# A change to a kernel

A Trainium2 kernel in Tile. Each change is traced through the code before it is run; then its result is given, and at the end why.

## The inputs

From the reference program:

~~~python
D_MODEL = 2048
BATCH = 1
SEQ = 256
DEPTH = 1
DEC_BATCH = 8
DEC_SEQ = 8
PAST_LEN = 2048
PAGE_SIZE = 128
D_A = D_MODEL
D_B = D_MODEL
CONV_A_WIDTH = 3
CONV_B_WIDTH = 31
D_FF = ((8 * D_MODEL // 3 + 255) // 256) * 256
RMS_EPS = 1e-6
LN_EPS = 1e-5
IN_SPLITS = [D_A, 2 * D_A, 3 * D_A, 3 * D_A + D_B, 3 * D_A + 2 * D_B, 3 * D_A + 2 * D_B + D_MODEL]
N_IN = 3 * D_A + 2 * D_B + 2 * D_MODEL
kernel_name = "hybrid_shortconv_conformerconv_decode_step"
_drawn_inputs = setup_inputs
def setup_inputs(seed: int = 0) -> dict:
    key = jax.random.key(seed)
    ks = jax.random.split(key, 20)
    f32 = jnp.float32
    nrm = lambda k, shape, scale: jax.random.normal(k, shape, f32) * scale
    return {
        "x_prompt": nrm(ks[0], (BATCH, SEQ, D_MODEL), 1.0),
        "x_sample": nrm(ks[1], (DEC_BATCH, DEC_SEQ, D_MODEL), 1.0),
        "state_conv_a": nrm(ks[2], (DEPTH, DEC_BATCH, CONV_A_WIDTH - 1, D_A), 0.5),
        "state_conv_b": nrm(ks[3], (DEPTH, DEC_BATCH, CONV_B_WIDTH - 1, D_B), 0.5),
        "norm_mix_g": 1.0 + nrm(ks[4], (DEPTH, D_MODEL), 0.02),
        "w_in": nrm(ks[5], (DEPTH, D_MODEL, N_IN), D_MODEL ** -0.5),
        "conv_a_w": nrm(ks[6], (DEPTH, CONV_A_WIDTH, D_A), CONV_A_WIDTH ** -0.5),
        "w_out_a": nrm(ks[7], (DEPTH, D_A, D_MODEL), D_A ** -0.5),
        "conv_b_w": nrm(ks[8], (DEPTH, CONV_B_WIDTH, D_B), CONV_B_WIDTH ** -0.5),
        "conv_b_bias": nrm(ks[9], (DEPTH, D_B), 0.02),
        "ln_b_g": 1.0 + nrm(ks[10], (DEPTH, D_B), 0.02),
        "ln_b_b": nrm(ks[11], (DEPTH, D_B), 0.02),
        "w_out_b": nrm(ks[12], (DEPTH, D_B, D_MODEL), D_B ** -0.5),
        "w_o": nrm(ks[13], (DEPTH, D_MODEL, D_MODEL), D_MODEL ** -0.5),
        "norm_ffn_g": 1.0 + nrm(ks[14], (DEPTH, D_MODEL), 0.02),
        "w_gate": nrm(ks[15], (DEPTH, D_MODEL, D_FF), D_MODEL ** -0.5),
        "w_up": nrm(ks[16], (DEPTH, D_MODEL, D_FF), D_MODEL ** -0.5),
        "w_down": nrm(ks[17], (DEPTH, D_FF, D_MODEL), D_FF ** -0.5),
        "final_norm_g": 1.0 + nrm(ks[18], (D_MODEL,), 0.02),
    }
def setup_inputs(seed=0):
    import zlib
    import numpy as np
    out = dict(_drawn_inputs(seed))
    spreads = {}
    factors = {'conv_b_bias': 4.284,
     'ln_b_g': 7.909,
     'ln_b_b': 8.0,
     'norm_ffn_g': 4.273,
     'final_norm_g': 2.845}
    for name, (base, spread) in spreads.items():
        noise = np.random.default_rng([zlib.crc32(name.encode()), seed]).standard_normal(out[name].shape)
        drawn = base * np.exp(spread * noise) if base else spread * noise
        out[name] = __import__('jax').numpy.asarray(drawn.astype(out[name].dtype))
    for name, factor in factors.items():
        out[name] = (out[name] * factor).astype(out[name].dtype)
    return out
~~~

## The kernel

This version passes the check below. Parts that the changes do not touch are left out, as marked.

~~~python
from contextlib import ExitStack
import concourse.bass as bass
import concourse.tile as tile
from concourse import mybir
from concourse.masks import make_identity
from concourse._compat import with_exitstack
F32 = mybir.dt.float32
F32R = mybir.dt.float32r
I32 = mybir.dt.int32
AF = mybir.ActivationFunctionType
ALU = mybir.AluOpType
PSUM = bass.MemoryType.PSUM
P = 128
D = 2048
NC = D // P
T = 320
TP = 256
SB, SS = 8, 8
TS = SB * SS
WA, WB = 3, 31
DFF = 5632
NF = DFF // P
RMS_EPS = 1e-6
LN_EPS = 1e-5
KP = 4
NB = 256
RAW_BUFS = 5
SPL_BUFS = 3
SLOTS = 100
DMA_AHEAD = 4
SPL_AHEAD = 2
@with_exitstack
def trunk_kernel(ctx: ExitStack, tc: tile.TileContext, a):
    nc = tc.nc
    ve, ac, te = nc.vector, nc.scalar, nc.tensor
    const = ctx.enter_context(tc.tile_pool(name="const", bufs=1))
    io = ctx.enter_context(tc.tile_pool(name="io", bufs=1))
    wp = ctx.enter_context(tc.tile_pool(name="wp", bufs=SPL_BUFS))
    cp = ctx.enter_context(tc.tile_pool(name="cp", bufs=SLOTS))
    sm = ctx.enter_context(tc.tile_pool(name="sm", bufs=1))
    ps_acc = ctx.enter_context(tc.tile_pool(name="ps_acc", bufs=6, space=PSUM))
    ps_t = ctx.enter_context(tc.tile_pool(name="ps_t", bufs=2, space=PSUM))
    uid = [0]
    def nm(s):
        uid[0] += 1
        return f"{s}_{uid[0]}"
    def slot(s, dt=F32, shape=(P, T)):
        return cp.tile(list(shape), dt, tag="c", name=nm(s))
    def pst(s, shape=(P, 512)):
        return ps_t.tile(list(shape), F32, tag="t", name=nm(s))
    HT = T // 2
    blk = [(0, P), (HT, P), (P, TS)]
    def alt(t):
        return t.rearrange("p (a b) -> p b a", a=2)
    def seq2(t):
        return t.rearrange("p (b a) -> p b a", a=2)
    def smp(t):
        return t.rearrange("p (a b) -> p a b", a=2)[:, :, P:HT]
    def two(t):
        return t.rearrange("p (a b) -> p a b", a=2)
    HD = D // 2
    sp, aq = nc.sync, nc.scalar
    xc = [None] * NC
    opened = [[None] * KP for _ in range(3)]
    W = T + 3 * NB
    lead = const.tile([P, NC + T], F32, name="lead")
    opening = io.tile([P, 2 * D], F32, tag="pair", name="opening")
    xone = io.tile([P, D], F32, tag="one", name="xone")
    gmix, xc[0] = lead[:, 0:NC], lead[:, NC : NC + T]
    for m in range(3):
        opened[m][0] = opening[:, m * NB : (m + 1) * NB]
    sp.dma_start(out=lead, in_=a["op0"])
    aq.dma_start(out=opening[:, 0:P], in_=a["op1"][:, 0:P])
    sp.dma_start(out=opening[:, P : 2 * NB], in_=a["op1"][:, P : 2 * NB])
    warmed = aq.dma_start(out=opened[2][0], in_=a["op1"][:, 2 * NB :]).ins
    for k in range(1, KP):
        o = opening[:, 3 * NB + (k - 1) * W : 3 * NB + k * W]
        for w0, w1 in ((0, T + NB), (T + NB, W)) if k == 1 else ((0, W),):
            sp.dma_start(out=o[:, w0:w1], in_=a["op2"][k - 1][:, w0:w1])
        xc[k] = o[:, 0:T]
        for m in range(3):
            opened[m][k] = o[:, T + m * NB : T + (m + 1) * NB]
    def load_x(c, n=1):
        if c < 10:
            o = xone[:, (c - 4) * T : (c + n - 4) * T]
            for i in range(n):
                xc[c + i] = o[:, i * T : (i + 1) * T]
        else:
            o = xc[c] = slot("xc")
        sp.dma_start(out=o, in_=a["xs"][:, c * T : (c + n) * T])
    idle = nc.const_aps.tensor(0.0, (P, 1), F32).bitcast(F32R)
    o = pst("spin")
    for _ in range(12):
        first = te.matmul(
            o[:, :T], idle.broadcast_to((P, P)), idle.broadcast_to((P, T)), start=True, stop=True, skip_group_check=True
        ).ins
    ident = const.tile([P, P], F32, name="ident")
    make_identity(nc, ident)
    ones = const.tile([P, P], F32, name="ones")
    nc.gpsimd.memset(ones, 1.0)
    ones_r = const.tile([P, P], F32R, name="ones_r")
    nc.gpsimd.memset(ones_r.bitcast(F32), 1.0)
    warm = const.tile([P, 1], F32, name="warm")
    prm = const.tile([P, 5 * P], F32, name="prm")
    def load_params():
        with tc.issue_after(last_load[0].ins):
            nc.sync.dma_start(out=prm[:, 0:624], in_=a["prm"])
    def col(i):
        return prm[:, i : i + 1]
    g_mix = lambda c: gmix[:, c : c + 1]
    g_fin = lambda c: col(c)
    g_ffn = lambda c: col(16 + c)
    b_cb = lambda c: col(32 + c)
    g_ln = lambda c: col(48 + c)
    b_ln = lambda c: col(64 + c)
    w_ca = lambda j, c: col(80 + j * 16 + c)
    w_cb = lambda j, c: col(128 + j * 16 + c)
    pieces = []
    units = []
    def unit(w, n0, k0, nk, acts, post, nj=2):
        u = {"post": post, "acts": acts, "nk": nk, "nj": nj, "pieces": []}
        for k in range(0, nk, KP):
            q = {"w": w, "n0": n0, "k0": k0 + k, "ka": k, "n": min(KP, nk - k), "nb": nj * P}
            u["pieces"].append(len(pieces))
            pieces.append(q)
        units.append(u)
    def group(specs):
        us = []
        for w, n0, acts, post in specs:
            us.append({"post": post, "acts": acts, "nk": NC, "nj": 2, "pieces": []})
            units.append(us[-1])
        for k in range(0, NC, KP):
            for u, (w, n0, _, _) in zip(us, specs):
                u["pieces"].append(len(pieces))
                pieces.append({"w": w, "n0": n0, "k0": k, "ka": k, "n": KP, "nb": NB})
        return us
    nload = [0]
    after_load = {}
    last_load = [None]
    nsplit = [0]
    def load_part(i, k, k1, eng):
        q = pieces[i]
        if "raw" not in q:
            q["raw"] = wp.tile([P, KP, NB], F32, tag="raw", bufs=RAW_BUFS, name=nm("raw"))
        last_load[0] = eng.dma_start(
            out=q["raw"][:, k:k1, :], in_=q["w"][q["n0"] // NB, :, q["k0"] + k : q["k0"] + k1, :]
        )
        return last_load[0].ins
    def load_to(i):
        while nload[0] <= min(i, len(pieces) - 1):
            load_part(nload[0], 0, pieces[nload[0]]["n"], sp)
            if nload[0] in after_load:
                after_load[nload[0]]()
            nload[0] += 1
    def split_to(i):
        while nsplit[0] <= min(i, len(pieces) - 1):
# ... lines 157 to 160 left out
            if "apart" in q:
                q["hi"] = [slot("wh", F32R)[:, :NB] for _ in range(n)]
                q["lo"] = [slot("wl", F32R)[:, :NB] for _ in range(n)]
                for k in range(n):
                    last_split["ac"] = ac.copy(out=q["hi"][k], in_=q["raw"][:, k, :]).ins
                    last_split["ve"] = ve.tensor_tensor(
                        out=q["lo"][k], in0=q["raw"][:, k, :], in1=q["hi"][k].bitcast(F32), op=ALU.subtract
# ... lines 168 to 170 left out
            h = wp.tile([P, KP, NB], F32R, tag="whi", name=nm("whi"))
            l = wp.tile([P, KP, NB], F32R, tag="wlo", name=nm("wlo"))
# ... lines 173 to 177 left out
    def split(q, k0, k1):
        last_split["ac"] = hi_part(q, k0, k1)
        last_split["ve"] = lo_part(q, k0, k1)
    def hi_part(q, k0, k1):
        ks = slice(k0, k1)
        return ac.copy(out=q["hi"][:, ks, :], in_=q["raw"][:, ks, :]).ins
    def lo_part(q, k0, k1):
        ks = slice(k0, k1)
        return ve.tensor_tensor(
            out=q["lo"][:, ks, :], in0=q["raw"][:, ks, :], in1=q["hi"][:, ks, :].bitcast(F32), op=ALU.subtract
        ).ins
    late = []
    def flush_late():
        for f in late:
            f()
        late.clear()
    bg = []
    credit = [0.0]
    def pump(us):
        credit[0] = min(credit[0], 0.0) + us
        while bg and credit[0] > 0:
            c, f = bg.pop(0)
            f()
            credit[0] -= c
    def drain():
        pump(1e9)
        credit[0] = 0.0
    def begin(u):
        acc = [ps_acc.tile([P, 512], F32, tag="acc", name=nm("acc")) for _ in range(u["nj"])]
# ... lines 207 to 209 left out
        def prod(q, k, j, which=None):
            kk = q["ka"] + k
            wh = q["hi"][:, k, j * P : (j + 1) * P]
            wl = q["lo"][:, k, j * P : (j + 1) * P]
            o = acc[j][:, :T]
            if which in (None, 0):
                last = te.matmul(o, wh, hi_(kk), start=(kk == 0), stop=False)
            if which in (None, 1):
                last = te.matmul(o, wh, lo_(kk), start=False, stop=False)
            if which in (None, 2):
                last = te.matmul(o, wl, hi_(kk), start=False, stop=(kk == nk - 1))
            return last.ins
        return acc, prod
    last_mm = [first]
    def run_group(us, at):
        on = [begin(u) for u in us]
        for k in range(KP):
            u0 = [pieces[u["pieces"][0]] for u in us]
            if k == 0:
# ... lines 229 to 231 left out
                for m in range(3):
                    at(0, m, k)
            else:
                turns = [(m, j, None) for m in range(3) for j in range(2)]
            for m, j, f in turns:
# ... lines 237 to 257 left out
    def run(u, budget, pre=None, ahead=SPL_AHEAD, more=0):
        acc, prod = begin(u)
# ... lines 260 to 271 left out
        if more:
            split_to(u["pieces"][-1] + ahead + more)
            with tc.issue_after(last_split["ac"]), tc.issue_after(last_split["ve"]):
                u["post"](acc)
        else:
            u["post"](acc)
    def hilo(val, s, halved=False):
        ho, vi = (lambda t: t, lambda t: t) if halved else (alt, seq2)
        h = slot(s + "h", F32R)
        l = slot(s + "l", F32R)
        ac.copy(out=ho(h), in_=vi(val))
        ve.tensor_tensor(out=ho(l), in0=vi(val), in1=ho(h.bitcast(F32)), op=ALU.subtract)
        return h, l
    def rsqrt(v, y, t, shape):
        s = tuple(slice(0, x) for x in shape)
        vv, yy, tt = v[s], y[s], t[s]
        ve.tensor_scalar(out=tt.bitcast(I32), in0=vv.bitcast(I32), scalar1=1, scalar2=None, op0=ALU.logical_shift_right)
        ve.tensor_scalar(
            out=yy.bitcast(I32), in0=tt.bitcast(I32), scalar1=-1.0, scalar2=float(0x5F3759DF), op0=ALU.mult, op1=ALU.add
        )
        for _ in range(3):
            ve.tensor_tensor(out=tt, in0=yy, in1=vv, op=ALU.mult)
            ve.scalar_tensor_tensor(out=tt, in0=tt, scalar=-0.5, in1=yy, op0=ALU.mult, op1=ALU.mult)
            ve.scalar_tensor_tensor(out=yy, in0=tt, scalar=1.5, in1=yy, op0=ALU.add, op1=ALU.mult)
    def halves(v):
        ac.copy(out=s_hi, in_=v)
        ve.tensor_tensor(out=s_lo, in0=v, in1=s_hi.bitcast(F32), op=ALU.subtract)
    def sums(p, halved=False):
        f = alt if halved else lambda t: t
        te.matmul(p[:, :T], ones_r, f(s_hi), start=True, stop=False)
        return te.matmul(p[:, :T], ones_r, f(s_lo), start=False, stop=True).ins
    def csum(dst, src, c):
        if c == 0:
            return ve.tensor_copy(out=dst, in_=src).ins
        return ve.tensor_tensor(out=dst, in0=dst, in1=src, op=ALU.add).ins
    rst = sm.tile([P, 3], F32, name="rst")
    rtmp = sm.tile([P, 3], F32, name="rtmp")
    rb = sm.tile([P, T], F32, name="rb")
    s_hi = sm.tile([P, T], F32R, name="s_hi")
    s_lo = sm.tile([P, T], F32R, name="s_lo")
    lnacc = sm.tile([P, T], F32, name="lnacc")
    lnv = sm.tile([P, T], F32, name="lnv")
    lnr = sm.tile([P, T], F32, name="lnr")
    lnt = sm.tile([P, T], F32, name="lnt")
# ... lines 316 to 318 left out
    def x_chunk(c):
        r_hi[c] = slot("rh", F32R)
        r_lo[c] = slot("rl", F32R)
        if c < 2:
            x_last["ve"] = ve.tensor_scalar(out=r_hi[c], in0=xc[c], scalar1=g_mix(c), scalar2=None, op0=ALU.mult).ins
        else:
            x_last["ac"] = ac.activation(out=r_hi[c], in_=xc[c], func=AF.Copy, scale=g_mix(c)).ins
        x_last["ve"] = ve.scalar_tensor_tensor(
            out=r_lo[c], in0=xc[c], scalar=g_mix(c), in1=r_hi[c].bitcast(F32), op0=ALU.mult, op1=ALU.subtract
        ).ins
    def x_square(c):
        q = slot("sq")
        x_last["ac"] = ac.activation(out=q, in_=xc[c], func=AF.Square).ins
        x_last["ve"] = csum(lnacc, q, c)
    def x_factor():
        p = pst("rps")
        halves(lnacc)
        with tc.issue_after(last_mm[0]):
            last_mm[0] = sums(p, True)
        ve.tensor_scalar(out=lnv, in0=p[:, :T], scalar1=1.0 / D, scalar2=RMS_EPS, op0=ALU.mult, op1=ALU.add)
        ac.activation(out=lnr, in_=lnv, func=AF.Sqrt)
        ac.activation(out=warm, in_=lnr[:, 0:1], func=AF.Sigmoid)
        ve.reciprocal(out=rb, in_=lnr)
        ve.tensor_tensor(out=lnt, in0=lnv, in1=rb, op=ALU.mult)
        ve.scalar_tensor_tensor(out=lnt, in0=lnt, scalar=-0.5, in1=rb, op0=ALU.mult, op1=ALU.mult)
        ve.scalar_tensor_tensor(out=rb, in0=lnt, scalar=1.5, in1=rb, op0=ALU.add, op1=ALU.mult)
    rbh = []
    def x_norm(c):
        if c == 0:
            rbh.append(slot("rbh"))
            ve.tensor_copy(out=alt(rbh[0]), in_=seq2(rb))
        hr = slot("hr")
        ve.scalar_tensor_tensor(out=hr, in0=xc[c], scalar=g_mix(c), in1=rbh[0], op0=ALU.mult, op1=ALU.mult)
        h_hi[c], h_lo[c] = hilo(hr, "h", True)
    acts_r = lambda: (r_hi, r_lo)
    acts_h = lambda: (h_hi, h_lo)
    win_ = [None]
    ex = [None] * NC
    def load_states(b):
        for c in (2 * b, 2 * b + 1):
            ex[c] = slot("ext", shape=(P, SB, WB - 1))
            with tc.issue_after(last_load[0].ins):
                nc.sync.dma_start(out=ex[c], in_=a["sb"][c])
    def states_through():
        with tc.issue_after(last_load[0].ins):
            nc.sync.dma_start(out=a["nb_old"], in_=a["state_conv_b"][0, :, SS : WB - 1, :])
    w_in = a["w_in"]
    O_B, O_C, O_V, O_GA, O_GB, O_SA, O_SB = (i * D for i in range(7))
    cb = [None] * NC
    sg = {}
    def conv_b_tasks(c, up):
        tasks = []
        win = []
        def first():
            if win_[0] is None:
                win_[0] = io.tile([P, 2, D], F32, tag="pair", name=nm("win"))
# ... lines 375 to 378 left out
            for i in range(5):
                g0 = 4 - i
                g1 = T // SS if i == 4 else TP // SS
                last = ac.copy(out=w[:, g0:g1, 8 * i : 8 * i + 8], in_=ub[:, 0 : g1 - g0, :]).ins
            with tc.issue_after(last):
                ac.copy(out=w[:, TP // SS :, 2:32], in_=ex[c])
            cb[c] = slot("cb")
            ac.activation(out=cb[c], in_=up, func=AF.Identity, scale=w_cb(WB - 1, c), bias=b_cb(c))
        def tap(j):
            o = cb[c].rearrange("p (g t) -> p g t", t=SS)
            ve.scalar_tensor_tensor(out=o, in0=win[0][:, :, j + 2 : j + 10], scalar=w_cb(j, c), in1=o, op0=ALU.mult, op1=ALU.add)
# ... lines 390 to 394 left out
    def post_gb(b, raw):
        def f(acc):
# ... lines 397 to 400 left out
            for j in range(2):
                s = slot("sg")
                if raw:
                    ve.tensor_tensor(out=s, in0=acc[j][:, :T], in1=rb, op=ALU.mult)
                    ac.activation(out=s, in_=s, func=AF.Sigmoid)
                else:
                    ac.activation(out=s, in_=acc[j][:, :T], func=AF.Sigmoid)
                sg[2 * b + j] = s
        return f
    def post_ga(b, raw):
        def f(acc):
            for j in range(2):
                c = 2 * b + j
                up = slot("up")
                ve.tensor_tensor(out=up, in0=acc[j][:, :T], in1=sg.pop(c), op=ALU.mult)
                if raw:
                    ve.tensor_tensor(out=up, in0=up, in1=rb, op=ALU.mult)
                nc.sync.dma_start(out=a["nb_new"][c], in_=up[:, TP - (WB - 1) : T])
                bg.extend(conv_b_tasks(c, up))
        return f
# ... lines 421 to 425 left out
    SR = SB * (WA - 1)
    def load_state_a():
        sta[0] = slot("sta", shape=(P, NC * SR))
        with tc.issue_after(last_load[0].ins):
            nc.sync.dma_start(out=sta[0], in_=a["sa"])
    def post_c(b):
        def f(acc):
            for j in range(2):
                s = slot("cs")
                ac.copy(out=s, in_=acc[j][:, :T])
                csb[2 * b + j] = s
        return f
    def post_v(b):
        def f(acc):
            for j in range(2):
                c = 2 * b + j
                cvp = slot("cvp")
                cve = slot("cve", shape=(P, SB, WA - 1 + SS))
                ac.copy(out=cve[:, :, 0 : WA - 1], in_=sta[0][:, c * SR : (c + 1) * SR].rearrange("p (b j) -> p b j", b=SB))
                ve.tensor_tensor(out=cvp, in0=acc[j][:, :T], in1=csb.pop(c), op=ALU.mult)
                ac.copy(out=cve[:, :, WA - 1 :], in_=cvp[:, TP:T].rearrange("p (b t) -> p b t", b=SB))
                if c == 0:
                    cvl[0] = slot("cvl", shape=(P, NC, 2 * (SB + 1)))
                ac.copy(
                    out=cvl[0][:, c].rearrange("p (i t) -> p i t", t=2),
                    in_=cvp[:, TP - SS : T].rearrange("p (i t) -> p i t", t=SS)[:, :, SS - 2 :],
                )
                if c == NC - 1:
                    nc.sync.dma_start(out=a["na"], in_=cvl[0])
                o = slot("ca")
                os_ = o[:, TP:T].rearrange("p (b t) -> p b t", b=SB)
                ac.activation(out=o, in_=cvp, func=AF.Copy, scale=w_ca(2, c))
                for t in (1, 0):
                    s_ = WA - 1 - t
# ... lines 460 to 464 left out
    def post_b(b):
        def f(acc):
            for j in range(2):
                c = 2 * b + j
                v = slot("av")
                ve.tensor_tensor(out=v, in0=acc[j][:, :T], in1=cva.pop(c), op=ALU.mult)
                a_hi[c], a_lo[c] = hilo(v, "a")
        return f
    mu = rb
    z_hi, z_lo = [None] * NC, [None] * NC
    def ln_tasks():
        tasks = []
        def mean():
            p = pst("mu")
            sums(p)
            ve.tensor_scalar(out=mu, in0=p[:, :T], scalar1=1.0 / D, scalar2=None, op0=ALU.mult)
        tasks.append((1.3, lambda: halves(lnacc)))
        tasks.append((0.5, mean))
        def center(c):
            ve.tensor_tensor(out=cb[c], in0=cb[c], in1=mu, op=ALU.subtract)
            q = slot("sq")
            ac.activation(out=q, in_=cb[c], func=AF.Square)
            csum(lnacc, q, c)
        for c in range(NC):
            tasks.append((0.8, lambda c=c: center(c)))
        def var():
            p = pst("var")
            sums(p)
            ve.tensor_scalar(out=lnv, in0=p[:, :T], scalar1=1.0 / D, scalar2=LN_EPS, op0=ALU.mult, op1=ALU.add)
            rsqrt(lnv, lnr, lnt, (P, T))
        tasks.append((1.3, lambda: halves(lnacc)))
        tasks.append((5.0, var))
        def norm(c):
            z = cb[c]
            ve.tensor_tensor(out=z, in0=z, in1=lnr, op=ALU.mult)
            s = slot("sz")
            ac.activation(out=s, in_=z, func=AF.Sigmoid, scale=g_ln(c), bias=b_ln(c))
            ve.tensor_scalar(out=z, in0=z, scalar1=g_ln(c), scalar2=b_ln(c), op0=ALU.mult, op1=ALU.add)
            ve.tensor_tensor(out=z, in0=z, in1=s, op=ALU.mult)
# ... lines 504 to 506 left out
    def zsplit(c):
        z_hi[c], z_lo[c] = hilo(cb[c], "z")
# ... lines 509 to 511 left out
    def post_gate(b):
        def f(acc):
            for j in range(2):
                s = slot("gt")
                ac.activation(out=s, in_=acc[j][:, :T], func=AF.Sigmoid)
                gts[2 * b + j] = s
        return f
    def post_ya(b):
        def f(acc):
            for j in range(2):
                c = 2 * b + j
                m_a[c] = slot("ma")
                ve.tensor_tensor(out=m_a[c], in0=acc[j][:, :T], in1=gts.pop(c), op=ALU.mult)
        return f
    def post_yb(b):
        def f(acc):
            for j in range(2):
                c = 2 * b + j
                t = slot("mt")
                ve.tensor_tensor(out=t, in0=acc[j][:, :T], in1=gts.pop(c), op=ALU.mult)
                ve.tensor_tensor(out=t, in0=t, in1=m_a[c], op=ALU.add)
                m_hi[c], m_lo[c] = hilo(t, "m")
        return f
# ... lines 535 to 537 left out
    def post_o(b):
        def f(acc):
            for j in range(2):
                c = 2 * b + j
                xr = slot("xr")
                nc.sync.dma_start(out=xr, in_=a["x"][:, c * T : (c + 1) * T])
                x2[c] = slot("x2")
                ve.tensor_tensor(out=x2[c], in0=acc[j][:, :T], in1=xr, op=ALU.add)
                h = slot("gh", F32R)
                l = slot("gl", F32R)
                ac.activation(out=alt(h), in_=seq2(x2[c]), func=AF.Copy, scale=g_ffn(c))
                ve.scalar_tensor_tensor(
                    out=alt(l), in0=seq2(x2[c]), scalar=g_ffn(c), in1=alt(h.bitcast(F32)), op0=ALU.mult, op1=ALU.subtract
                )
                g_hi[c], g_lo[c] = h, l
                q = slot("sq")
                ac.activation(out=q, in_=x2[c], func=AF.Square)
                csum(facc, q, c)
        return f
    def ffn_stat():
        p = pst("fv")
        halves(facc)
        sums(p)
        ve.tensor_scalar(out=lnv, in0=p[:, :T], scalar1=1.0 / D, scalar2=RMS_EPS, op0=ALU.mult, op1=ALU.add)
        rsqrt(lnv, rf, lnt, (P, T))
    f_hi, f_lo = [None] * NF, [None] * NF
    fp = {}
    def post_g(f0):
        def f(acc):
            for j in range(2):
                t = slot("ft")
                s = slot("fs")
                ve.tensor_tensor(out=t, in0=acc[j][:, :T], in1=rf, op=ALU.mult)
                ac.activation(out=s, in_=t, func=AF.Sigmoid)
                ve.tensor_tensor(out=t, in0=t, in1=s, op=ALU.mult)
                ve.tensor_tensor(out=t, in0=t, in1=rf, op=ALU.mult)
                fp[f0 + j] = t
        return f
    def post_u(f0):
        def f(acc):
            for j in range(2):
                t = fp.pop(f0 + j)
                ve.tensor_tensor(out=t, in0=acc[j][:, :T], in1=t, op=ALU.mult)
                f_hi[f0 + j], f_lo[f0 + j] = hilo(t, "f")
        return f
    def post_d1(b):
        def f(acc):
            for j in range(2):
                c = 2 * b + j
                o = x2[c]
                if c < CT:
                    ve.tensor_tensor(out=o, in0=acc[j][:, :T], in1=o, op=ALU.add)
                else:
                    x2[c] = slot("x3")
                    ve.tensor_tensor(out=alt(x2[c]), in0=seq2(acc[j][:, :T]), in1=seq2(o), op=ALU.add)
        return f
    xgt = []
    def xg(c, t0=0, n=T):
        t, k = (xgt[0], c) if c < 12 else (xgt[1], c - 12)
        return t[:, k * T + t0 : k * T + t0 + n]
    def post_d2(c0, n):
        def f(acc):
            if not xgt:
                xgt.extend((io.tile([P, 2 * D], F32, tag="pair", name=nm("xg")), io.tile([P, D], F32, tag="one", name=nm("xg"))))
            for j in range(n):
# ... lines 603 to 605 left out
                q = slot("sq")
                ac.activation(out=q, in_=x3, func=AF.Square)
                ve.tensor_scalar(out=xg(c), in0=x3, scalar1=g_fin(c), scalar2=-0.5, op0=ALU.mult, op1=ALU.mult)
                csum(facc, q, c)
                if c == 0:
                    ac.activation(out=warm, in_=facc[:, 0:1], func=AF.Sqrt)
            for k in range(2 * c0, min(2 * c0 + 4, HF)):
                pack(k)
        return f
    CT = NC - 2
    pk = []
    gfin = []
    xt, xrow, acc_end = [], [], []
    sqp = sm.tile([P, 3], F32, name="sqp")
    sqt = sm.tile([P, 3], F32, name="sqt")
    sqv = sm.tile([P, 3], F32, name="sqv")
    fold = sm.tile([P, P], F32R, name="fold")
    def pack(k):
        pk.append(slot("pk", F32R, (P, 3 * TS)))
        for i, v in enumerate((f_lo, f_hi, f_hi)):
            ac.copy(out=two(pk[k][:, i * TS : (i + 1) * TS]), in_=smp(v[HF + k]))
    def end_prep(n):
        if n == 0:
            t = slot("gfin", shape=(P, NB))
            nc.sync.dma_start(out=t, in_=a["final_norm_g"][CT * P : D].partition_broadcast(P))
            ve.tensor_scalar(out=t, in0=t, scalar1=-0.5, scalar2=None, op0=ALU.mult)
            gfin.append(t)
            for h in (0, TS):
                nc.gpsimd.tensor_tensor(out=fold[:, h : h + TS], in0=ident[:, 0:TS], in1=ident[:, TS:P], op=ALU.add)
    Q = 32
    QB = ((0, 1, 2, 3), (5, 6, 7, 8), (4, 9))
    def turn_prep(n):
        if n == 0:
            xt.append(io.tile([P, D], F32, tag="one", name=nm("xt")))
            for j in range(2):
                ve.transpose(out=xt[0][:, j * T : (j + 1) * T], in_=x2[CT + j])
            xrow.extend(slot("xrow") for _ in range(3))
            nc.gpsimd.memset(xrow[2][TS:P, :NB], 0.0)
            return
        v = xt[0][:, : 2 * T].rearrange("p (j t) -> p j t", j=2)
        moves = [(i, b, a_) for i in range(3) for b in range(len(QB[i])) for a_ in range(P // Q)]
        with tc.issue_after(last_split["ac"]), tc.issue_after(last_split["ve"]):
            for m, (i, b, a_) in enumerate(moves[(n - 1) * 8 : n * 8]):
                o = xrow[i][b * Q : (b + 1) * Q, :NB].rearrange("p (j t) -> p j t", j=2)
                (ac.copy, ve.tensor_copy)[m % 2](
                    out=o[:, :, a_ * Q : (a_ + 1) * Q], in_=v[a_ * Q : (a_ + 1) * Q, :, QB[i][b] * Q : (QB[i][b] + 1) * Q]
                )
    def seed(n):
        if n in (1, 2, 3):
            acc_end.append(ps_acc.tile([P, 512], F32, tag="acc", name=nm("acc")))
            ac.copy(out=acc_end[-1][:, :NB], in_=xrow[n - 1][:, :NB])
    def run_rows(u):
        acc = acc_end
        accw = ps_acc.tile([P, 512], F32, tag="acc", name=nm("acc"))
        def part_of(q, s, k):
            return alt(q[s][k] if "apart" in q else q[s][:, k, :])
        def block(i, q, k):
            kk = q["ka"] + k
# ... lines 664 to 667 left out
            if i < 2:
                te.matmul(o, h[:, t0 : t0 + P], wh, start=False, stop=False, skip_group_check=True)
                te.matmul(o, l[:, t0 : t0 + P], wh, start=False, stop=False, skip_group_check=True)
                last_mm[0] = te.matmul(o, h[:, t0 : t0 + P], wl, start=False, stop=en, skip_group_check=True).ins
            else:
                te.matmul(o, packed(kk), wh, start=False, stop=False, skip_group_check=True)
                last_mm[0] = te.matmul(o, packed(kk), wl, start=False, stop=False, skip_group_check=True).ins
        def packed(kk):
            return pk[kk][:, 0:P]
# ... lines 677 to 685 left out
        ends = [(pi, k) for pi in u["pieces"][1:] for k in range(pieces[pi]["n"])]
        def blocks(i, k0, k1):
            with tc.issue_after(last_mm[0]):
                for pi, k in ends[k0:k1]:
                    block(i, pieces[pi], k)
        A, B, S = Out(0, acc[0]), Out(1, acc[1]), Out(2, accw)
        n_ = len(ends)
        def high():
            with tc.issue_after(last_mm[0]):
                for x, (pi, k) in enumerate(ends):
                    last_mm[0] = te.matmul(
                        acc[2][:, :NB], packed(pieces[pi]["ka"] + k), part_of(pieces[pi], "hi", k), start=False,
                        stop=(x == n_ - 1), skip_group_check=True,
                    ).ins
        def low():
            with tc.issue_after(last_mm[0]):
                for x, (pi, k) in enumerate(ends):
                    last_mm[0] = te.matmul(
                        accw[:, :NB], pk[pieces[pi]["ka"] + k][:, TS : TS + P],
                        part_of(pieces[pi], "lo", k), start=(x == 0),
                        stop=False, skip_group_check=True,
                    ).ins
        zh, zl = slot("zh", F32R), slot("zl", F32R)
        def folded():
            with tc.issue_after(last_mm[0]):
                for z in (zh, zl):
                    last_mm[0] = te.matmul(
                        accw[:, :NB], fold, z[:, :NB], start=False, stop=(z is zl), skip_group_check=True
                    ).ins
        blocks(0, 0, 8)
        row_sums()
        blocks(0, 8, n_)
        A.squares()
        A.factor()
        A.rows()
        blocks(1, 0, n_ - 10)
        A.spread()
        A.part(0, 4)
        A.part(4, 8)
        A.part(8, CT)
        blocks(1, n_ - 10, n_)
        B.squares()
        B.factor()
        B.rows()
        high()
        B.spread()
        B.part(0, 4)
        ac.copy(out=zh[:, :NB], in_=acc[2][:, :NB])
        S.dve(ve.tensor_tensor, out=zl[:, :NB], in0=acc[2][:, :NB], in1=zh[:, :NB].bitcast(F32), op=ALU.subtract)
        B.part(4, 8)
        B.part(8, CT)
        S.gather()
        low()
        folded()
        S.squares()
        S.turn()
        S.factor()
        S.scaled()
    def row_sums():
        ft = slot("ft")
        ve.transpose(out=ft, in_=facc)
        nb = T // Q
        rs = slot("rs")
        ve.tensor_reduce(
            out=rs[:, :nb], in_=ft.rearrange("p (b t) -> p b t", t=Q), op=ALU.add, axis=mybir.AxisListType.X
        )
        for a_ in range(1, P // Q):
            ac.copy(out=rs[:Q, a_ * nb : (a_ + 1) * nb], in_=rs[a_ * Q : (a_ + 1) * Q, :nb])
        tot = rs[:Q, 64 : 64 + nb]
        ve.tensor_reduce(
            out=tot, in_=rs[:Q, : 4 * nb].rearrange("p (a b) -> p b a", b=nb), op=ALU.add, axis=mybir.AxisListType.X
        )
        ve.tensor_scalar(out=tot, in0=tot, scalar1=1.0 / D, scalar2=RMS_EPS, op0=ALU.mult, op1=ALU.add)
        for b in range(P // Q):
            for i in range(3):
                g = QB[i][b % len(QB[i])]
                ac.copy(out=sqp[b * Q : (b + 1) * Q, i : i + 1], in_=tot[:, g : g + 1])
    dv = [None]
    class Out:
        def __init__(self, i, acc):
            self.i, self.n, self.t0 = i, blk[i][1], blk[i][0]
            self.s = slice(i, i + 1)
            self.q = rst[:, self.s]
            self.y = acc[:, :NB]
            self.acc = acc
            self.dst = (None, a[f"y_{i}"] if i < 2 else None, a[f"t_{i}"])
            self.out = [None, None]
        def dve(self, f, **kw):
            if dv[0] is None:
                dv[0] = f(**kw).ins
            else:
                with tc.issue_after(dv[0]):
                    dv[0] = f(**kw).ins
        def squares(self):
            junk = slot("junk", shape=(P, NB))
            ac.activation(out=junk, in_=self.y, func=AF.Square, scale=D**-0.5, accum_out=sqt[:, self.s])
        def factor(self):
            q, s, n = self.q, self.s, P
            ac.activation(out=rtmp[:n, s], in_=sqt[:n, s], func=AF.Sqrt, bias=sqp[:n, s])
            v = sqv[:n, s]
            self.dve(ve.tensor_tensor, out=v, in0=sqt[:n, s], in1=sqp[:n, s], op=ALU.add)
            self.dve(ve.reciprocal, out=q, in_=rtmp[:n, s])
            self.dve(ve.scalar_tensor_tensor, out=rtmp[:n, s], in0=q, scalar=v, in1=q, op0=ALU.mult, op1=ALU.mult)
            self.dve(ve.scalar_tensor_tensor, out=q, in0=rtmp[:n, s], scalar=-3.0, in1=q, op0=ALU.add, op1=ALU.mult)
        def spread(self):
            self.rb = pst("rbp", (P, P))[:, : self.n]
            with tc.issue_after(last_mm[0]):
                last_mm[0] = te.matmul(
                    self.rb, self.q[: self.n].broadcast_to((self.n, P)), ident[: self.n, : self.n], is_transpose=True,
                    start=True, stop=True,
                ).ins
        def rows(self):
            o = slot("yr", shape=(P, NB))
            self.dve(ve.scalar_tensor_tensor, out=o, in0=self.y, scalar=self.q, in1=gfin[0], op0=ALU.mult, op1=ALU.mult)
            nc.sync.dma_start(out=self.dst[2], in_=o)
        def gather(self):
            self.cols = []
            for t, c, n in ((xgt[0], 0, 4), (xgt[0], 4, 4), (xgt[0], 8, 4), (xgt[1], 12, CT - 12)):
                c0 = (c - 12 if c >= 12 else c) * T
                o = slot("cols", shape=(P, n * TS))
                ac.copy(
                    out=o.rearrange("p (c a t) -> p c a t", c=n, a=2),
                    in_=t[:, c0 : c0 + n * T].rearrange("p (c a t) -> p c a t", c=n, a=2)[:, :, :, P:HT],
                )
                self.cols += [o[:, i : i + P] for i in range(0, n * TS, P)]
        def turn(self):
            self.rows_ = [ps_acc.tile([P, 512], F32, tag="acc", name=nm("acc")) for _ in range(2)] + [pst("rows")]
            with tc.issue_after(last_mm[0]):
                for k in range(CT // 2):
                    r, m = (0, k) if k < 4 else (2, 0) if k == 4 else (1, k - 5)
                    last = te.matmul(
                        self.rows_[r][:, m * P : (m + 1) * P], self.cols[k], ident,
                        is_transpose=True, start=(m == 0), stop=True, skip_group_check=True,
                    ).ins
            last_mm[0] = last
        def scaled(self):
            w, w2 = 5 * P, CT // 2 * P
            o = wp.tile([P, KP * NB], F32, tag="raw", bufs=RAW_BUFS, name=nm("yo"))
            for h in range(2):
                c = slice(h * 2 * P, (h + 1) * 2 * P)
                ac.activation(out=o[:, c], in_=self.rows_[0][:, c], func=AF.Copy, scale=self.q)
                if h == 0:
                    nc.sync.dma_start(out=self.dst[2][:, c], in_=o[:, c])
            ac.activation(out=o[:, 4 * P : w], in_=self.rows_[2][:, :P], func=AF.Copy, scale=self.q)
            nc.scalar.dma_start(out=self.dst[2][:, 2 * P : w], in_=o[:, 2 * P : w])
            self.dve(
                ve.tensor_scalar, out=o[:, w:w2], in0=self.rows_[1][:, : w2 - w], scalar1=self.q, scalar2=None, op0=ALU.mult
            )
            nc.sync.dma_start(out=self.dst[2][:, w:w2], in_=o[:, w:w2])
            for h in range(2):
                p, c = slice(h * TS, (h + 1) * TS), slice(h * P, (h + 1) * P)
                self.dve(
                    ve.scalar_tensor_tensor, out=o[p, w2:], in0=self.y[p, c], scalar=self.q[p], in1=gfin[0][p, c],
                    op0=ALU.mult, op1=ALU.mult,
                )
            nc.sync.dma_start(out=self.dst[2][:, w2:], in_=o[:, w2:])
        def part(self, c0, c1, eng=nc.sync):
            n, w = self.n, 1024 // self.n
            while c0 < c1:
                h = c0 * n // 1024
                e = min(c1, 12 if c0 < 12 else CT, (h + 1) * w)
                if self.out[h] is None:
                    self.out[h] = wp.tile([P, KP * NB], F32, tag="raw", bufs=RAW_BUFS, name=nm("yo"))
                o = self.out[h][:, (c0 - h * w) * n : (e - h * w) * n]
                t, k = (xgt[0], c0) if c0 < 12 else (xgt[1], c0 - 12)
                v = t[:, k * T : (k + e - c0) * T].rearrange("p (c t) -> p c t", t=T)[:, :, self.t0 : self.t0 + n]
                r = self.rb.unsqueeze(1).broadcast_to((P, e - c0, n))
                self.dve(ve.tensor_tensor, out=o.rearrange("p (c t) -> p c t", t=n), in0=v, in1=r, op=ALU.mult)
                eng.dma_start(out=self.dst[1][:, c0:e, :], in_=o)
                c0 = e
    wg, wu, wd = a["w_gate"], a["w_up"], a["w_down"]
    seq = []
    def add(w, n0, k0, nk, acts, post, budget, nj=2, **kw):
        unit(w, n0, k0, nk, acts, post, nj)
        seq.append((len(units) - 1, budget, kw))
    def mark(f):
        seq.append((f, 0, None))
    def in_turn(f, *v):
        with tc.issue_after(x_last["ac"]), tc.issue_after(x_last["ve"]):
            return f(*v)
    def open_split(m, k):
        q = pieces[m]
        for c0, c1 in ((0, P), (P, NB)) if (m, k) == (0, 0) else ((0, NB),):
            h = ac.copy(out=q["hi"][:, k, c0:c1], in_=opened[m][k][:, c0:c1])
        l = ve.tensor_tensor(out=q["lo"][:, k, :], in0=opened[m][k], in1=q["hi"][:, k, :].bitcast(F32), op=ALU.subtract)
        x_last["ac"], x_last["ve"] = h.ins, l.ins
    x_at = [(1, 0, 0), (1, 0, 0), (1, 0, 3), (1, 1, 0), (1, 1, 2), (1, 2, 0), (1, 2, 2), (2, 0, 0), (2, 0, 2), (2, 1, 0)]
    sq_at = [(0, 0, 2), (0, 0, 3), (1, 0, 2), (1, 1, 1), (1, 1, 3), (1, 2, 1), (1, 2, 3), (2, 0, 1), (2, 0, 3)]
    sq_at += [(2, 1, 1), (2, 1, 2), (2, 1, 3), (2, 2, 0), (2, 2, 1), (2, 2, 2), (2, 2, 3)]
    def at_start(r, m, k):
        if (r, m) == (0, 0):
            if k == 0:
                with tc.issue_after(warmed_act.ins):
                    x_chunk(0)
                    x_last["ac"] = warmed_act.ins
            else:
                in_turn(x_chunk, k)
            for i in range(3):
                in_turn(open_split, i, k)
        if (r, m, k) in sq_at:
            in_turn(x_square, sq_at.index((r, m, k)))
        if (r, m, k) == (0, 1, KP - 1):
            in_turn(x_chunk, 4)
            in_turn(x_chunk, 5)
            split_to(3)
            for h in (0, 2):
                x_last["ac"] = in_turn(hi_part, pieces[3], h, h + 2)
                x_last["ve"] = in_turn(lo_part, pieces[3], h, h + 2)
        for i, v in enumerate(x_at):
            if v == (r, m, k):
                in_turn(x_chunk, 6 + i)
# ... lines 897 to 906 left out
    def pre_h(base, of):
        def f(n):
            for c in range((base + n) * NC // of, (base + n + 1) * NC // of):
                x_norm(c)
        return f
    BG1, BG2, BG3 = 1.1, 1.1, 1.25
    first_units = group([
        (w_in, O_GB, acts_r, post_gb(0, True)),
        (w_in, O_GA, acts_r, post_ga(0, True)),
        (w_in, O_GB + NB, acts_r, post_gb(1, True)),
    ])
    add(w_in, O_GA + NB, 0, NC, acts_r, post_ga(1, True), 0, pre=pre_h(0, 12))
    add(w_in, O_GB + 2 * NB, 0, NC, acts_r, post_gb(2, True), 0.9, pre=pre_h(4, 12))
    add(w_in, O_GA + 2 * NB, 0, NC, acts_r, post_ga(2, True), 0.9, pre=pre_h(8, 12))
    for b in range(3, NC // 2):
        add(w_in, O_GB + b * NB, 0, NC, acts_h, post_gb(b, False), BG1)
# ... lines 923 to 941 left out
    HF = NF // 2
    for half in range(2):
# ... lines 944 to 948 left out
        if half == 0:
            for b in range(NC // 2):
                add(wd, b * NB, 0, HF, acts, post_d1(b), 0)
        else:
            for b in range(CT // 2):
                add(wd, b * NB, HF, HF, acts, post_d2(2 * b, 2), 0, **{0: {"pre": turn_prep}, 1: {"pre": end_prep}, CT // 2 - 1: {"pre": seed, "more": 1}}.get(b, {}))
            unit(wd, CT * P, HF, HF, acts, None)
            u_end = units[-1]
            for p_ in u_end["pieces"][1:3]:
                pieces[p_]["apart"] = True
            mark(lambda: run_rows(u_end))
    with tc.issue_after(warmed):
        warmed_act = ac.activation(out=warm, in_=ones[:, 0:1], func=AF.Sqrt)
    nload[0] = 3
    load_x(4, 2)
# ... lines 964 to 972 left out
    for what, budget, kw in seq:
        if callable(what):
            what()
        else:
            run(units[what], budget, **kw)
_WS = ["w_in", "w_out_a", "w_out_b", "w_o", "w_gate", "w_up", "w_down"]
_OUTS = [
# ... lines 980 to 984 left out
    ("na", (P, NC, (SB + 1) * (WA - 1))),
    ("nb_new", (NC, P, WB - 1 + TS)),
    ("nb_old", (SB, WB - 1 - SS, D)),
]
def _rows(np, x):
    return x.reshape(-1, NC, P).transpose(2, 1, 0)
def _halved(np, x):
    return np.concatenate([x[..., 0::2], x[..., 1::2]], axis=-1)
def _lay_in(np, i):
    f = {k: np.asarray(v) for k, v in i.items()}
    o = {}
    for n in _WS:
        w = f[n].reshape(f[n].shape[-2:])
        o[n] = w.reshape(w.shape[0] // P, P, -1, NB).transpose(2, 1, 0, 3)
    x = np.concatenate([f["x_prompt"].reshape(TP, D), f["x_sample"].reshape(TS, D)])
    xr = _rows(np, x)
    o["x"] = xr.reshape(P, NC * T)
# ... lines 1002 to 1012 left out
    names = ("final_norm_g", "norm_ffn_g", "conv_b_bias", "ln_b_g", "ln_b_b", "conv_a_w", "conv_b_w")
    rows = np.concatenate([f[n].reshape(-1, P) for n in names])
    o["prm"] = rows.T
    o["sa"] = _rows(np, f["state_conv_a"]).reshape(P, -1)
    o["sb"] = _rows(np, f["state_conv_b"]).transpose(1, 0, 2)
# ... lines 1018 to 1020 left out
def _lay_out(np, y):
    def rows(v, n):
        return v.reshape(NC, P, n).transpose(2, 0, 1).reshape(n, D)
    na = rows(y["na"].transpose(1, 0, 2), (SB + 1) * (WA - 1))
    nb = rows(y["nb_new"], WB - 1 + TS)
    new = nb[WB - 1 :].reshape(SB, SS, D)
    samples = y["t_2"].reshape(2, TS, NC // 2, P).transpose(1, 2, 0, 3).reshape(TS, D)
    yb = [
        np.concatenate([y[f"y_{i}"].transpose(2, 1, 0).reshape(n, -1), y[f"t_{i}"]], axis=1)
        for i, n in enumerate((P, P))
    ] + [samples]
    return (
        np.stack(yb[:2], axis=1).reshape(1, TP, D),
        np.stack([yb[2][: TS // 2], yb[2][TS // 2 :]], axis=1).reshape(SB, SS, D),
        np.ascontiguousarray(na[: WA - 1])[None, None],
        np.ascontiguousarray(nb[: WB - 1])[None, None],
# ... lines 1037 to 1039 left out
def kernel(**inputs):
# ... lines 1041 to 1047 left out
    for name, x in _lay_in(_np, inputs).items():
        arrays[f"in_{name}"] = x
        args[name] = nc.dram_tensor(f"in_{name}", x.shape, _mybir.dt.from_np(x.dtype), kind="ExternalInput").ap()
    for name, shape in _OUTS:
        args[name] = nc.dram_tensor(f"out_{name}", shape, F32, kind="ExternalOutput").ap()
    with _tile.TileContext(nc, schedule_with_timeline_sim=True) as tc:
        trunk_kernel(tc, args)
    r = _run(nc, [arrays], core_ids=[0])
    return _lay_out(_np, {name: r.results[0][f"out_{name}"] for name, _ in _OUTS})
~~~

## The check

Each version is built for the chip and then run in the instruction-level simulator with its race detector on. The run must end, and the outputs must be finite and agree with the reference within bounds. A version can fail by a data race, a semaphore race, a deadlock, NaN or inf, wrong values, a read of memory that it has not written, or a refusal by the build. The simulator fills memory that was never written with NaN and refuses most reads of bytes that still belong to an earlier tile. Tile gives a tile its slot at its first write; tiles of one tag take their slots in the order in which the code first writes them, while other ready work may be reordered; a deadlock over slots is found when the kernel is built.

## Change 1, to the kernel above

~~~diff
--- before.py
+++ after.py
@@ -38,7 +38,7 @@
     wp = ctx.enter_context(tc.tile_pool(name="wp", bufs=SPL_BUFS))
     cp = ctx.enter_context(tc.tile_pool(name="cp", bufs=SLOTS))
     sm = ctx.enter_context(tc.tile_pool(name="sm", bufs=1))
-    ps_acc = ctx.enter_context(tc.tile_pool(name="ps_acc", bufs=6, space=PSUM))
+    ps_acc = ctx.enter_context(tc.tile_pool(name="ps_acc", bufs=4, space=PSUM))
     ps_t = ctx.enter_context(tc.tile_pool(name="ps_t", bufs=2, space=PSUM))
     uid = [0]
     def nm(s):
@@ -89,10 +89,10 @@
             o = xc[c] = slot("xc")
         sp.dma_start(out=o, in_=a["xs"][:, c * T : (c + n) * T])
     idle = nc.const_aps.tensor(0.0, (P, 1), F32).bitcast(F32R)
-    o = pst("spin")
+    o = ps_t.tile([P, 2, 512], F32, tag="t", name="spin")
     for _ in range(12):
         first = te.matmul(
-            o[:, :T], idle.broadcast_to((P, P)), idle.broadcast_to((P, T)), start=True, stop=True, skip_group_check=True
+            o[:, :, :T], idle.broadcast_to((P, P)), idle.unsqueeze(1).broadcast_to((P, 2, T)), start=True, stop=True, skip_group_check=True
         ).ins
     ident = const.tile([P, P], F32, name="ident")
     make_identity(nc, ident)
~~~

### Trace

1. The diff, hunk by hunk.
- Hunk 1: pool `ps_acc` goes from `bufs=6` to `bufs=4`. It touches tag "acc", tiles `[P, 512]` F32, one PSUM bank each.
- Hunk 2a: the spin tile goes from `pst("spin")`, `[P, 512]`, to `[P, 2, 512]` F32 under tag "t" of `ps_t` (`bufs=2`).
- Hunk 2b: the twelve warm-up matmuls write `o[:, :, :T]`, shape (128, 2, 320), with moving operand `idle.unsqueeze(1).broadcast_to((P, 2, T))`.

2. PSUM space. Tiles of one tag share slots sized to the largest tile of the tag. The spin tile is 2 × 512 × 4 = 4096 bytes per partition, two banks, so each "t" slot becomes 4096 bytes. `ps_t`: 2 × 4096 = 8192. `ps_acc`: 4 × 2048 = 8192. Total 16384 bytes, the 8 banks × 2048 of a partition. Before: 6 × 2048 + 2 × 2048 = 16384. The allocation fits exactly.

3. The new matmul's output. `o[:, :, :T]` has steps [512, 2], [1, 320] in F32 elements. Block 0 covers bytes 0 to 1279 of the tile, block 1 bytes 2048 to 3327. Block 0 lies in the tile's first bank, block 1 in its second. Columns: 2 × 320 = 640. The moving operand also streams 640 elements per partition. Is this one legal instruction? The Trainium skill, "PSUM — Partial Sum Buffer", states that one matmul output has at most 512 columns and targets a single bank, each bank being a separate SRAM. The Trainium skill, "TensorE: Matmul & The Clock Gate", caps the moving operand at 128×512, with an exception only for FP8 DoubleRow. Here the operand is F32R. The instruction exceeds 512 on both sides and spans two banks. It is illegal on trip 0 of `for _ in range(12)`, and trips 6 and 11 are identical. The old form, 320 columns in one bank, was inside both limits.

4. Does `skip_group_check=True` lift this? By its name it concerns accumulation groups. With `start=True, stop=True` every matmul is its own group. The flag changes neither the 640 columns nor the bank span, so the hardware limit of step 3 stands.

5. Inputs of that matmul. `idle` is the same constant 0.0 from `nc.const_aps`, broadcast with step 0. No new bytes are read. The printed lines have no reader of the spin tile; only `first` survives, in `last_mm = [first]`, as an ordering anchor. The twelve matmuls are neighbours on TensorE and rewrite the same tile in program order. No race or unwritten read comes from here.

6. Four "acc" slots against the opening group. `group` gets three specs, each with `"nj": 2`. `run_group` does `on = [begin(u) for u in us]`, and `begin` makes `u["nj"]` tiles: 3 × 2 = 6 tiles. A slot is given at the first write. For k = 1 to 3, `turns = [(m, j, None) for m in range(3) for j in range(2)]` writes all six accumulators in each k step. Pieces are laid out k-major: for k0 = 0, pieces 0, 1, 2 belong to units 0, 1, 2; for k0 = 4, pieces 3, 4, 5; up to k0 = 12, pieces 9, 10, 11. An accumulator is released only after its `post` reads it, after `kk == nk - 1` = 15.

7. Does this close a cycle? Four tiles take slots 0 to 3. The fifth and sixth, which belong to at least one stalled unit, wait for a release. A release needs unit 0's later pieces, 3, 6 and 9. `whi`/`wlo` have `SPL_BUFS = 3`: pieces 0, 1, 2 hold all three slots, and piece 3 waits for one of them. If pieces 0 and 1 drain, pieces 3 and 4 enter. Piece 5, of the stalled unit 2, then needs a slot and holds it, piece 2 still holds its own. One slot remains: 6, then 7 pass through it, then piece 8 of unit 2 takes it, as same-tag tiles are first written in code order. Piece 9 finds all three held by 2, 5, 8, so unit 0 never reaches kk = 15. That is a slot deadlock, found at build.

8. Lines left out: the rest of `run_group`, `split_to` and `begin`, so step 7 rests on the printed piece layout only.

9. The tail. `seed` makes three "acc" tiles, `run_rows` adds `accw`, `turn` adds two. `seed(1..3)` runs as `pre` of a unit holding two accumulators: five wanted against four. In `turn`, `accw` stays live until `scaled` reads `self.y`; acc[0] to acc[2] are read out earlier, so the two `rows_` tiles find slots. This is at most a second slot shortage, later in the program.

10. Ranking. The 640-column, two-bank matmul is certain and is met while the kernel is traced, before any "acc" tile is written. Slot scheduling happens only on leaving the TileContext, so the deadlock of step 7 would come after it. Forecast: the build refuses the spin matmul; the deadlock is next in line.

Verdict before the run: the build refuses it (chance of passing: 2 in 100).

### Result

The version deadlocked.

~~~text
DeadlockException: Deadlock detected!
Tile win_157_898 (needed by I-899, InstMemset from kernel.py::377) is waiting for a slot of tag 'pair' of pool 'io' (bufs=1); all of that tag's slots are held by opening_77.
Tile raw_49_338 (needed by I-339, InstDMACopy from kernel.py::145) is waiting for a slot of tag 'raw' of pool 'wp' (bufs=5); all of that tag's slots are held by raw_1_126, raw_2_129, raw_35_285, raw_3_131, raw_4_134.
Tile acc_17_150 (needed by I-169, InstMatmult from kernel.py::216) is waiting for a slot of tag 'acc' of pool 'ps_acc' (bufs=4); all of that tag's slots are held by acc_13_146, acc_14_147, acc_15_148, acc_16_149.
Tile whi_33_267 (needed by I-269, InstTensorCopy from kernel.py::183) is waiting for a slot of tag 'whi' of pool 'wp' (bufs=3); all of that tag's slots are held by whi_11_144, whi_7_140, whi_9_142.
If the tiles on a line above must be live at the same time, raise bufs= for their tag or give some of them another tag.
  line 1053, in kernel: with _tile.TileContext(nc, schedule_with_timeline_sim=True) as tc:
~~~

## Why change 1 failed

Another version passed the same check. Against the failing version (the hunks that bear on the fault; 2 others are left out):

~~~diff
--- before.py
+++ after.py
@@ -38,7 +38,7 @@
     wp = ctx.enter_context(tc.tile_pool(name="wp", bufs=SPL_BUFS))
     cp = ctx.enter_context(tc.tile_pool(name="cp", bufs=SLOTS))
     sm = ctx.enter_context(tc.tile_pool(name="sm", bufs=1))
-    ps_acc = ctx.enter_context(tc.tile_pool(name="ps_acc", bufs=4, space=PSUM))
+    ps_acc = ctx.enter_context(tc.tile_pool(name="ps_acc", bufs=6, space=PSUM))
     ps_t = ctx.enter_context(tc.tile_pool(name="ps_t", bufs=2, space=PSUM))
     uid = [0]
     def nm(s):
@@ -89,10 +89,10 @@
             o = xc[c] = slot("xc")
         sp.dma_start(out=o, in_=a["xs"][:, c * T : (c + n) * T])
     idle = nc.const_aps.tensor(0.0, (P, 1), F32).bitcast(F32R)
-    o = ps_t.tile([P, 2, 512], F32, tag="t", name="spin")
+    o = pst("spin")
     for _ in range(12):
         first = te.matmul(
-            o[:, :, :T], idle.broadcast_to((P, P)), idle.unsqueeze(1).broadcast_to((P, 2, T)), start=True, stop=True, skip_group_check=True
+            o[:, :T], idle.broadcast_to((P, P)), idle.broadcast_to((P, T)), start=True, stop=True, skip_group_check=True
         ).ins
     ident = const.tile([P, P], F32, name="ident")
     make_identity(nc, ident)
~~~

The cause is `ps_acc` with `bufs=4`. `on = [begin(u) for u in us]` makes 3 × 2 = 6 "acc" tiles, and `turns = [(m, j, None) for m in range(3) for j in range(2)]` writes all six within a k step of the first pieces. The rule comes from the code and the message: tiles of one tag that must be live together need as many slots. The message shows acc_13 to acc_16 holding the four slots and acc_17, the fifth tile, waiting at its first matmul, I-169.

The first four are freed only after `post`, which follows `kk == nk - 1` and needs pieces 3, 6 and 9 for unit 0 and pieces 4, 7 and 10 for unit 1. whi_33, likely piece 3's, waits while whi_7, whi_9 and whi_11, likely pieces 0 to 2, hold all three slots; piece 2's readers include the matmuls that lack an accumulator. The "raw" and "pair" lines are likely consequences.

Hunk 1 cures it: `bufs=6` fits the six tiles, which protected these lines in the passing kernel. Hunk 2 returns "t" slots to 2048 bytes, so 6 × 2048 + 2 × 2048 = 16384 fits; two-bank slots would need 20480.

The Trainium skill, "PSUM — Partial Sum Buffer", allows a matmul 512 columns in one bank, yet the message raises nothing against the 640-column spin matmul; the passing version lacks it.

On a chip. The build stops while the instructions are being ordered, so no program exists and nothing reaches a chip.

The trace in hindsight. Step 10 went wrong: "The 640-column, two-bank matmul is certain and is met while the kernel is traced". It assumed the builder enforces the one-bank limit at the `te.matmul` call, and no printed line shows such a check. Step 3's count, 2 × 320 = 640 over two banks, is right; whether a later build stage refuses it is not run. Steps 6 and 7 had a fault that follows from printed lines alone, six tiles from `begin` against `bufs=4`, and it deserved first rank.

Step 7's walk is also off: "If pieces 0 and 1 drain, pieces 3 and 4 enter", ending at piece 9. The message shows three early "whi" tiles still held and the next one waiting, so the stall likely comes at piece 3. Step 9's "five wanted against four" was not reached.

To carry over. When a change lowers `bufs` of a PSUM tag, count the tiles of that tag whose accumulation must be open at once; a count above `bufs` is a build-time deadlock. Rank it above a refusal that depends on a builder check no printed line shows.
